# A change to a kernel

A Trainium2 kernel in Tile for eight cores. Each change is traced through the code before it is run; then its result is given, and at the end why.

## The inputs

From the reference program:

~~~python
D_MODEL = 1024
BATCH = 1
SEQ = 256
DEPTH = 1
NSA_HEADS = 8
NSA_KV_GROUPS = 2
NSA_HPG = NSA_HEADS // NSA_KV_GROUPS
NSA_HEAD_DIM = 64
NSA_WIDTH = NSA_HEADS * NSA_HEAD_DIM
NSA_KV_WIDTH = NSA_KV_GROUPS * NSA_HEAD_DIM
CMP_BLK = 32
CMP_STRIDE = 16
CMP_HID = 256
SEL_BLK = 64
N_SEL = 16
WINDOW = 512
Q_BLK = 128
ROPE_THETA = 10000.0
GDN_HEADS = 4
GDN_HEAD_DIM = 128
GDN_WIDTH = GDN_HEADS * GDN_HEAD_DIM
CONV_K = 4
GDN_CHUNK = 64
MIX_WIDTH = NSA_WIDTH + GDN_WIDTH
IN_SPLITS = (NSA_WIDTH, 6 * NSA_KV_WIDTH, 3 * NSA_HEADS, 3 * GDN_WIDTH, GDN_WIDTH, GDN_HEADS, GDN_HEADS)
IN_COLS = NSA_WIDTH + 6 * NSA_KV_WIDTH + 3 * NSA_HEADS + 4 * GDN_WIDTH + 2 * GDN_HEADS
PEER_HEADS = 8
PEER_TOPK = 16
N_KEYS = 128
N_EXPERTS = N_KEYS * N_KEYS
PEER_DKEY = 256
PEER_TBLK = 128
NEG_INF = -1e30
FORCE = 1e4
kernel_name = 'hybrid_nsa_gdn_peer'
_drawn_inputs = setup_float32
def setup_float32(seed: int = 0) -> dict:
    key = jax.random.key(0)
    ks = jax.random.split(key, 20)
    f32 = jnp.float32
    nrm = lambda k, shape, s: jax.random.normal(k, shape, f32) * s
    dt = jnp.exp(jax.random.uniform(ks[10], (DEPTH, GDN_HEADS), f32, math.log(1e-3), math.log(1e-1)))
    return {
        'x': nrm(ks[0], (BATCH, SEQ, D_MODEL), 1.0),
        'attn_norm': 1.0 + nrm(ks[1], (DEPTH, D_MODEL), 0.02),
        'w_in': nrm(ks[2], (DEPTH, D_MODEL, IN_COLS), D_MODEL ** -0.5),
        'nsa_q_gain': 1.0 + nrm(ks[3], (DEPTH, NSA_HEAD_DIM), 0.02),
        'nsa_k_gain': 1.0 + nrm(ks[4], (DEPTH, 3, NSA_HEAD_DIM), 0.02),
        'cmp_pos': nrm(ks[5], (DEPTH, 2, CMP_BLK, NSA_HEAD_DIM), 0.1),
        'cmp_w1': nrm(ks[6], (DEPTH, 2, CMP_BLK * NSA_HEAD_DIM, CMP_HID), (CMP_BLK * NSA_HEAD_DIM) ** -0.5),
        'cmp_w2': nrm(ks[7], (DEPTH, 2, CMP_HID, NSA_HEAD_DIM), CMP_HID ** -0.5),
        'gdn_conv': nrm(ks[8], (DEPTH, CONV_K, 3 * GDN_WIDTH), CONV_K ** -0.5),
        'gdn_a_log': jnp.log(jax.random.uniform(ks[9], (DEPTH, GDN_HEADS), f32, 1.0, 16.0)),
        'gdn_dt_bias': dt + jnp.log(-jnp.expm1(-dt)),
        'gdn_out_gain': 1.0 + nrm(ks[11], (DEPTH, GDN_HEAD_DIM), 0.02),
        'w_out': nrm(ks[12], (DEPTH, MIX_WIDTH, D_MODEL), MIX_WIDTH ** -0.5),
        'ffn_norm': 1.0 + nrm(ks[13], (DEPTH, D_MODEL), 0.02),
        'peer_w_query': nrm(ks[14], (DEPTH, D_MODEL, PEER_HEADS * PEER_DKEY), D_MODEL ** -0.5),
        'peer_subkeys': nrm(ks[15], (DEPTH, 2, N_KEYS, PEER_DKEY // 2), (PEER_DKEY // 2) ** -0.5),
        'peer_u': nrm(ks[16], (DEPTH, N_EXPERTS, D_MODEL), D_MODEL ** -0.5),
        'peer_v': nrm(ks[17], (DEPTH, N_EXPERTS, D_MODEL), 0.5),
    }
def setup_float32(seed=0):
    import zlib
    import numpy as np
    out = dict(_drawn_inputs(seed))
    spreads = {}
    factors = {'nsa_q_gain': 4.114, 'nsa_k_gain': 4.711}
    for name, (base, spread) in spreads.items():
        noise = np.random.default_rng([zlib.crc32(name.encode()), seed]).standard_normal(out[name].shape)
        drawn = base * np.exp(spread * noise) if base else spread * noise
        out[name] = jnp.asarray(drawn.astype(out[name].dtype))
    for name, factor in factors.items():
        out[name] = (out[name] * factor).astype(out[name].dtype)
    return out
def setup_inputs():
    return {k: jnp.asarray(v).astype(jnp.bfloat16) for k, v in setup_float32(0).items()}
~~~

## The kernel

This version passes the check below. Parts that the changes do not touch are left out, as marked.

~~~python
import contextlib
import math
import ml_dtypes
import numpy as np
import concourse.bass as bass
from concourse import mybir
F32 = mybir.dt.float32
BF = mybir.dt.bfloat16
F32R = mybir.dt.float32r
U16 = mybir.dt.uint16
ACT = mybir.ActivationFunctionType
ALU = mybir.AluOpType
AX = mybir.AxisListType
GROUPS = [list(range(8))]
# ... lines 15 to 22 left out
def _constants():
    p = np.arange(128)
    i, j = p[None, :], p[:, None]
    f = {}
    f["ident"] = (i == j).astype(np.float32)
    f["utri"] = (j <= i).astype(np.float32)
    pos = np.arange(256, dtype=np.float64)
    inv = np.exp(-math.log(10000.0) * 2.0 * np.arange(32) / 64)
    ang = pos[:, None] * inv[None]
    cs, sn = np.cos(ang), np.sin(ang)
    f["cos"] = np.concatenate([cs, cs], 1).reshape(2, 128, 64).transpose(1, 0, 2).reshape(128, 128)
    f["sin"] = np.concatenate([sn, sn], 1).reshape(2, 128, 64).transpose(1, 0, 2).reshape(128, 128)
    cend = np.minimum(p * 16 + 31, 255)
    f["ccos"] = np.concatenate([cs[cend], cs[cend]], 1)
    f["csin"] = np.concatenate([sn[cend], sn[cend]], 1)
    f["anyc"] = np.stack([(p >= 31), np.ones(128)], 1).astype(np.float32)
    a = {"ident": f["ident"], "ones": np.ones((128, 128))}
    b = {}
    b["mstu"] = np.where(i > j, 0.0, NEG)
    b["mstl"] = np.where(i < j, 0.0, -NEG)
    b["minc"] = np.where(i >= j, 0.0, NEG)
    b["zero"] = np.zeros((128, 128))
    b["mcau"] = np.where(i <= j, 0.0, NEG)
    n = np.arange(16)
    for tt in range(2):
        b["mc%d" % tt] = np.where((n[None] * 16 + 31 <= tt * 128 + p[:, None]) & (n[None] < 15), 0.0, NEG)
# ... lines 49 to 56 stand in the diff
            off[k] = (at, at + v.shape[1])
            at += v.shape[1]
# ... lines 59 to 72 stand in the diff
        keep = {"ca", "cb", "cf", "wsel", "xsel", "wq", "skn", "ogf", "gfb", "mixT", "mixA", "x2A0", "x2A1", "sA", "pay", "sqx",
                "sS_", "skT", "onr", "eps", "resid", "mhalf"}
        pools = [tc.sbuf_pool(name="pb", bufs=1)]
        phase = [pools[0].__enter__()]
        banks = {"a": 3, "n": 2, "g": 1, "u": 2}
        def T(shape, dt, name, tag=None):
            pool = sb if name in keep or tag in ("g8", "ut") else phase[-1]
            if tag is None:
                return pool.tile(shape, dt, name=name)
            if tag == "t1":
                return pool.tile(shape, dt, name=name, bufs=2)
            return pool.tile(shape, dt, name=name, tag="tag_" + tag, bufs=tags[tag])
        def PS(tag, dt=F32):
            return psp.tile([128, 512 if dt == F32 else 1024], dt, name="b" + tag, tag=tag, bufs=banks[tag])
        def bc(col, n):
            return col.to_broadcast([128, n])
        def bmid(m, a):
            return m.rearrange("p (x b) -> p x b", x=1).to_broadcast([m.shape[0], a, m.shape[1]])
        def bin_(m, b):
            return m.rearrange("p (a x) -> p a x", x=1).to_broadcast([m.shape[0], m.shape[1], b])
        SC.preload_act_table_set("silu_and_others")
        pid = SY.partition_id()
# ... lines 95 to 98 left out
        for tt in range(2):
            SY.dma_start(out=xt[:, tt, :], in_=xsrc[:, tt, :])
        ca = T(list(aarr.shape), BF, "ca")
        SC.dma_start(out=ca[:], in_=adram[:])
        gn = T([8, 2, 128], BF, "gn")
        SC.dma_start(out=gn[:, 0, :], in_=ins["attn_norm"][0].rearrange("(k p) -> k p", p=128))
# ... lines 105 to 107 left out
        def wl(dst, at, n):
            SY.dma_start(out=dst, in_=w_in[:, :, bass.ds(at, n)])
# ... lines 110 to 112 left out
        cf = T(list(farr.shape), F32, "cf")
        cb = T(list(barr.shape), BF, "cb")
# ... lines 115 to 119 left out
        SY.dma_start(out=cwn[:, 0, :], in_=conv[:, bass.ds(hd * 128 + 512, 128)])
        SY.dma_start(out=cwn[:, 1, :], in_=conv[:, bass.ds(hd * 128, 128)])
        wl(Wc[:, :, 256:384], hd * 128 + 1304, 128)
        SY.dma_start(out=cwn[:, 2, 0:64], in_=conv[:, bass.ds(pid * 64 + 1024, 64)])
        SY.dma_start(out=cwn[:, 2, 64:128], in_=conv[:, bass.ds(oth * 64 + 1024, 64)])
        wl(Wt[:, :, 192:193], hd + 3352, 1)
        wl(Wt[:, :, 193:194], hd + 3356, 1)
        SY.dma_start(out=hb[:, 0:1], in_=ins["gdn_dt_bias"][0:1, bass.ds(hd, 1)].to_broadcast([128, 1]))
        SY.dma_start(out=hb[:, 1:2], in_=ins["gdn_a_log"][0:1, bass.ds(hd, 1)].to_broadcast([128, 1]))
        SY.dma_start(out=cf[:], in_=fdram[:])
        SY.dma_start(out=cb[:], in_=bdram[:])
# ... lines 131 to 137 left out
        SY.dma_start(out=qkg[:, 0, :], in_=ins["nsa_q_gain"][0:1, :].to_broadcast([128, 64]))
        SY.dma_start(out=qkg[:, 1, :], in_=ins["nsa_k_gain"][0, 1:2, :].to_broadcast([128, 64]))
        SY.dma_start(out=qkg[:, 2, :], in_=ins["nsa_k_gain"][0, 2:3, :].to_broadcast([128, 64]))
        SY.dma_start(out=kcg[:], in_=ins["nsa_k_gain"][0, 0:1, :].to_broadcast([128, 64]))
        SY.dma_start(out=cpos[:], in_=ins["cmp_pos"][0].rearrange("j i d -> i j d"))
        for jj in range(2):
            src = ins["cmp_w1"][0, jj].rearrange("(i d) h -> d i h", d=64)
            for h in range(2):
                SY.dma_start(out=w1[h][jj * 64 : jj * 64 + 64], in_=src[:, h * 16 : h * 16 + 16, :])
# ... lines 147 to 152 left out
        A = {k: ca[:, a:e] for k, (a, e) in aoff.items()}
        B = {k: cb[:, a:e] for k, (a, e) in boff.items()}
        Fc = {k: cf[:, a:e] for k, (a, e) in foff.items()}
        idb, onesb, idf = A["ident"], A["ones"], Fc["ident"]
        w2b = T([128, 2, 2, 64], BF, "w2b")
        for jj in range(2):
            SY.dma_start(out=w2b[:, jj], in_=ins["cmp_w2"][0, jj].rearrange("(h p) d -> p h d", p=128))
        skn = T([128, 2, 128], BF, "skn")
        SY.dma_start(out=skn[:], in_=ins["peer_subkeys"][0].rearrange("j n d -> n j d"))
        SY.dma_start(out=ogb[64:128, :], in_=ins["gdn_out_gain"][0].rearrange("(p o) -> p o", o=1)[bass.ds((pid % 2) * 64, 64), :])
        SY.dma_start(out=gfb[:], in_=ins["ffn_norm"][0].rearrange("(p o) -> p o", o=1)[bass.ds(pid * 128, 128), :])
        usrc = ins["peer_u"][0].rearrange("(q i p) d -> q p i d", i=4, p=128)
        vsrc = ins["peer_v"][0].rearrange("(q i p) d -> q p i d", i=4, p=128)
# ... lines 166 to 172 stand in the diff
        wq = T([128, 8, 256], BF, "wq")
        wsrc = ins["w_out"][0].rearrange("(s r p) d -> s p r d", s=2, p=64)
        load_uv(u_nat, usrc, "u", 0)
        for h in range(2):
            SY.dma_start(out=wsel[h * 64 : h * 64 + 64], in_=wsrc[h][:, :, bass.ds(pid * 128, 128)])
        SY.dma_start(out=xsel[:], in_=xsrc[:, :, bass.ds(pid * 128, 128)])
        SY.dma_start(out=wq[:], in_=ins["peer_w_query"][0].rearrange("(k p) c -> p k c", p=128))
        for q in range(1, 4):
            load_uv(u_nat, usrc, "u", q)
        uT = [T([128, 8, 512], BF, "uT%d" % q, "ut") for q in range(4)]
# ... lines 183 to 185 left out
        GP.memset(eps[:], 1e-6)
        onec = T([128, 1], F32, "onec")
        GP.memset(onec[:], 1.0)
        mhalf = T([128, 2], F32, "mhalf")
        GP.memset(mhalf[:], -0.5)
        yy = T([128, 2, 128], BF, "yy")
        GP.memset(yy[:], 0.0)
        xc = T([128, 3, 260], F32R, "xc", "sh3")
        zf = T([128, 4], F32, "zf")
        GP.memset(zf[:], 0.0)
        for m in range(3):
            GP.tensor_copy(xc[:, m, 0:4], zf[:])
# ... lines 198 to 200 left out
        def weave(*gens):
            live = [[next(g), i, g] for i, g in enumerate(gens)]
            while live:
                live.sort(key=lambda e: e[:2])
                e = live[0]
                try:
                    e[0] = max(e[0], next(e[2]))
                except StopIteration:
                    live.pop(0)
# ... lines 210 to 223 left out
        def heat(count):
            pw = PS("n")
            for _ in range(2 * count):
                mm(pw[:, 0:256], lhsT=warm[:, 0:128], rhs=warm[:], start=True, stop=True)
        heat(5)
        for tt in range(2):
            SC.activation(junk[:], xt[:, tt, :], ACT.Square, accum_out=ss[:, tt : tt + 1])
            for k in range(8):
                PE.transpose(xp(k)[:, tt * 128 : tt * 128 + 128], xt[:, tt, k * 128 : k * 128 + 128], idb)
            if tt == 0:
                p = PS("g", BF)
                PE.transpose(p[:, 0:8], gn[:, 0, :], idb[0:8, 0:8])
                DVE.tensor_copy(cols[:, 0:8], p[:, 0:8])
            DVE.tensor_scalar(ss[:, tt : tt + 1], ss[:, tt : tt + 1], 1.0 / 1024, 1e-6, ALU.mult, ALU.add)
            GP.tensor_tensor(r[:, tt : tt + 1], ss[:, tt : tt + 1], mhalf[:, tt : tt + 1], ALU.pow)
        for k in range(4):
            SC.activation(xgh[:, k, :], xp(k), ACT.Copy, scale=ga32[:, k : k + 1])
            DVE.tensor_scalar(xgh[:, k + 4, :], xp(k + 4), ga32[:, k + 4 : k + 5], None, ALU.mult)
        for tt in range(2):
            DVE.tensor_scalar(dgh[:, tt, :], idb, r[:, tt : tt + 1], None, ALU.mult)
            DVE.scalar_tensor_tensor(dgl[:, tt, :], idb, r[:, tt : tt + 1], dgh[:, tt, :], ALU.mult, ALU.subtract)
# ... lines 245 to 253 left out
        def widen(m):
            (GP if m else DVE).tensor_tensor(dgw[:, m * 4 : m * 4 + 4, :], bmid(idb, 4), bin_(cw[:, m * 4 : m * 4 + 4], 128), ALU.mult)
# ... lines 256 to 260 left out
        def lows():
            for k in range(8):
                yield (18.6, 19.0, 19.7, 20.3, 20.6, 23.1, 23.5, 24.3)[k]
                DVE.scalar_tensor_tensor(xgl[:, k, :], xp(k), ga32[:, k : k + 1], xgh[:, k, :], ALU.mult, ALU.subtract)
        chan_proj(0)
        p = PS("g", BF)
        for m in range(3):
            PE.transpose(p[:, 4 * m : 4 * m + 4], cwn[:, m, :], idb[0:4, 0:4])
# ... lines 269 to 272 left out
        for s, dg in enumerate((dgh, dgl)):
            mm(pr[:, 0:256], lhsT=onesb, rhs=dg[:].rearrange("p a b -> p (a b)"), start=s == 0, stop=s == 1)
        SC.activation(rbc[:], pr[:, 0:256], ACT.Copy)
# ... lines 276 to 285 left out
        SC.preload_act_table_set("natural_log_exp_and_others")
# ... lines 287 to 292 left out
        onr = T([128, 128], F32R, "onr")
        GP.tensor_copy(onr[:], onesb)
        def quad(ps):
            return ps[:].rearrange("p (a c b) -> p a c b", a=2, c=2)
        def values():
            yield 20.5
            chan.append(PS("n")[:, 0:256])
            chan_proj(2)
            heat(2)
            yield 21.5
            DVE.tensor_tensor(xc[:, 2, 3:259], chan[2], rbc[:], ALU.mult)
            yield 24.8
            p = conv4(2)
            sv = T([128, 384], F32, "sv", "n15")
            xv = T([128, 384], F32, "xv", "n15")
            yield 25.2
            DVE.tensor_scalar(sv[:, 0:256], p[:, 0:256], -85.0, None, ALU.max)
            SC.activation(xv[:, 0:256], p[:, 0:256], ACT.Copy)
            yield 27.0
            SC.activation(sv[:, 0:256], sv[:, 0:256], ACT.Exp, scale=-1.0)
            yield 27.7
            SC.activation(sv[:, 0:256], sv[:, 0:256], ACT.Ln, bias=onec[:])
            yield 28.25
            SC.activation(sv[:, 0:256], sv[:, 0:256], ACT.Exp, scale=-1.0)
            GP.tensor_tensor(vT[:], sv[:, 0:256], xv[:, 0:256], ALU.mult)
        def gdn():
# ... lines 319 to 389 left out
            Ad, X, Al = [], [], []
# ... lines 391 to 430 left out
            R = [X[c][:, :, 1, :] for c in range(2)]
# ... lines 432 to 487 left out
        def turned():
            yield 28.7
            sc3 = yy_["sc3"]
            pt = PS("g", BF)
            for c in range(2):
                c_ = slice(c * 128, c * 128 + 128)
                PE.transpose(pt[:, c_], kq[:, 0, c_], idb)
                PE.transpose(pt[:, 256 + c * 128 : 384 + c * 128], vT[:, c_], idb)
            for at, e, dst, a, s in ((29.05, DVE, vb[:, 0, :], 256, 2), (29.55, SC, kb1[:], 128, 1), (30.15, SC, kd0[:], 0, 0), (30.65, DVE, vb[:, 1, :], 384, 3)):
                yield at
                if e is SC:
                    SC.activation(dst, pt[:, a : a + 128], ACT.Copy, scale=sc3[:, s : s + 1])
                else:
                    DVE.tensor_scalar(dst, pt[:, a : a + 128], sc3[:, s : s + 1], None, ALU.mult)
        def gdn_tail():
            yield 35.8
            po2, os_ = yy_["po2"], yy_["os"]
            for c in range(2):
                DVE.scalar_tensor_tensor(yy[:, c, 64:128], po2[c][:, 0:64], os_[:, c : c + 1], gz[:, c, :], ALU.mult, ALU.mult)
            DVE.tensor_copy(ogf[64:128, 0:1], ogb[64:128, :])
            DVE.tensor_copy(ogf[:, 1:2], gfb[:])
            yield 36.4
            py = PS("a", BF)
            for c in range(2):
                PE.transpose(py[:, c * 128 : c * 128 + 128], yy[:, c, :], idb)
            SC.activation(mixT[64:128, :], py[64:128, 0:256], ACT.Copy, scale=ogf[64:128, 0:1])
        def u_tile(i, eng=None):
            p = PS("u", BF)
            p3 = p[:].rearrange("p (k e) -> p k e", k=8)
            for k in range(8):
                PE.transpose(p3[:, k, :], u_nat[i // 4][:, i % 4, k * 128 : k * 128 + 128], idb)
            o = uT[i // 4][:, :, (i % 4) * 128 : (i % 4) * 128 + 128]
            if (eng or (DVE, SC)[i % 2]) is SC:
                SC.activation(o, p3, ACT.Copy)
            else:
                DVE.tensor_copy(o, p3)
        hx = T([128, 4, 15], F32, "hx")
        hg = T([128, 4, 15], F32, "hg")
        h2_ = T([128, 4, 15], F32, "h2_")
# ... lines 527 to 576 left out
        def compress_k():
# ... lines 578 to 616 left out
            DVE.tensor_tensor(kcr[0:15, 32:64], kcy[0:15, 0, 32:64], kcy[0:15, 1, 0:32], ALU.add)
            DVE.tensor_scalar(dk[0:15, 0:15], idf[0:15, 0:15], kss[0:15, :], None, ALU.mult)
# ... lines 619 to 625 left out
            for tt in range(2):
                mm(pc3[:, tt, 0:15], lhsT=qT[:, tt * 128 : tt * 128 + 128], rhs=kcT[:, 0:15], start=True, stop=False)
                mm(pc3[:, tt, 0:15], lhsT=idb, rhs=B["mc%d" % tt][:, 0:15], start=False, stop=True)
            yield 35.7
            DVE.tensor_reduce(nm[:, :, 2], pc3[:, :, 0:15], AX.X, ALU.max, negate=True)
# ... lines 631 to 640 left out
            for tt in range(2):
                PE.transpose(pct[0:15, tt * 128 : tt * 128 + 128], Pcb[:, tt, 0:15], idb)
            yield 37.7
            DVE.tensor_copy(pcT[0:15].rearrange("p a b -> p (a b)"), pct[0:15, 0:256])
        def compress_v():
            yield 31.3
            ph = PS("u")
            for g in range(4):
                yield 31.3 + 0.45 * g
                hidden(ph, 1, g // 2, g % 2)
            yield 33.6
            gelu(ph, 1)
            yield 34.4
            gelu2(1)
            yield 35.3
            pc = second(1)
            yield 36.2
            SC.activation(vc[0:15, :], pc[0:15, 0:64], ACT.Copy)
# ... lines 659 to 661 left out
        def gates():
            yield 29.5
            pz = PS("u")
            for tt in range(2):
                for k in range(8):
                    if k % 4 == 0:
                        yield 29.6 + 0.8 * tt + 0.1 * k
                    mm(pz[:, tt * 195 : tt * 195 + 195], lhsT=xgh[:, k, tt * 128 : tt * 128 + 128], rhs=Wt[:, k, 194:389], start=k == 0, stop=k == 7)
            yield 31.1
            SC.activation(tok[:, 0, 194:389], pz[:, 0:195], ACT.Copy, scale=r[:, 0:1])
            DVE.tensor_scalar(tok[:, 1, 194:389], pz[:, 195:390], r[:, 1:2], None, ALU.mult)
            yield 31.6
            SC.activation(sg[:], tok[:, :, 194:261], ACT.Exp, scale=-1.0)
            DVE.tensor_scalar(sg[:], sg[:], 1e37, None, ALU.min)
            yield 32.2
            SC.activation(sg[:], sg[:], ACT.Ln, bias=onec[:])
            SC.activation(sg[:], sg[:], ACT.Exp, scale=-1.0)
            GP.tensor_tensor(gz[:], sg[:, :, 3:67], tok[:, :, 197:261], ALU.mult)
            GP.tensor_copy(vsw[:].rearrange("p t a d -> p t (a d)"), tok[:, :, 261:389])
        def attend():
            GP.tensor_scalar(qkg[:, 0, :], qkg[:, 0, :], 0.125, None, ALU.mult)
            for tt in range(2):
                for nm_, dst in (("cos", cosg), ("sin", sing)):
                    GP.tensor_tensor(dst[:, tt], bmid(Fc[nm_][:, tt * 64 : tt * 64 + 64], 3), qkg[:], ALU.mult)
            ptok = [PS("n"), PS("n")]
            for tt in range(2):
                t_ = slice(tt * 128, tt * 128 + 128)
# ... lines 689 to 696 left out
            SC.activation(tok[:, 0, 0:192], ptok[0][:, 0:192], ACT.Copy, scale=r[:, 0:1])
            SC.activation(sqt[:, 0], tok[:, 0, 0:192], ACT.Square)
            yield 29.8
            DVE.tensor_scalar(tok[:, 1, 0:192], ptok[1][:, 0:192], r[:, 1:2], None, ALU.mult)
            SC.activation(sqt[:, 1], tok[:, 1, 0:192], ACT.Square)
            DVE.tensor_reduce(ms[:], sqt[:].rearrange("p t (a d) -> p t a d", a=3), AX.X, ALU.add)
            yield 30.5
            SC.activation(ms[:], ms[:], ACT.Ln, scale=1.0 / 64, bias=eps[:])
            SC.activation(ms[:], ms[:], ACT.Exp, scale=-0.5)
# ... lines 706 to 715 left out
            DVE.tensor_tensor(half(rp, 0), half(yc, 0), half(ys, 1), ALU.subtract)
            DVE.tensor_tensor(half(rp, 1), half(yc, 1), half(ys, 0), ALU.add)
            yield 32.0
            DVE.tensor_tensor(rp[:].rearrange("p t a d -> p (t a) d"), rp[:].rearrange("p t a d -> p (t a) d"), bin_(ms[:].rearrange("p t a -> p (t a)"), 64), ALU.mult)
# ... lines 720 to 723 left out
            for tt in range(2):
                t_ = slice(tt * 128, tt * 128 + 128)
                PE.transpose(pq[0:64, t_], rp[:, tt, 0, :], idf)
                for a in range(2):
                    PE.transpose(pkk3[0:64, a, t_], rp[:, tt, 1 + a, :], idf)
            SC.activation(qT[:], pq[0:64, 0:256], ACT.Copy)
# ... lines 730 to 735 left out
            for tt in (1, 0):
                L = 128 * (tt + 1)
                t_ = slice(tt * 128, tt * 128 + 128)
                s3 = sps[tt][:, 0 : 2 * L].rearrange("p (a l) -> p a l", a=2)
                mm(s3, lhsT=qT[:, t_], rhs=kT[:, :, 0:L], start=True, stop=False)
                mm(s3[:, :, tt * 128 : L], lhsT=idb, rhs=bmid(B["mcau"], 2), start=False, stop=True)
                yield 35.6 - 0.7 * tt
                DVE.tensor_reduce(nm[:, tt, 0:2], s3, AX.X, ALU.max, negate=True)
# ... lines 744 to 746 left out
            for tt in (1, 0):
                L = 128 * (tt + 1)
                yield 36.9 - 0.8 * tt
                DVE.reciprocal(ft[:, tt, 0:2], zs[:, tt, 0:2])
                DVE.tensor_tensor(ft[:, tt, 0:2], ft[:, tt, 0:2], gate[:, tt, 1:3], ALU.mult)
                for a in range(2):
                    DVE.tensor_scalar(Pb[:, tt, a, 0:L], Pf[:, tt, a, 0:L], ft[:, tt, a : a + 1], None, ALU.mult)
                for a in range(2):
                    for b in range(tt + 1):
                        ix = 2 * tt + a * (tt + 1) + b
# ... lines 757 to 762 stand in the diff
                o = pov[0:64, tt * 128 : tt * 128 + 128]
                mm(o, lhsT=vc[0:15, :], rhs=pcT[0:15, tt, :], start=True, stop=False)
                for a in range(2):
                    for b in range(tt + 1):
                        mm(o, lhsT=vsw[:, b, a, :], rhs=pT[:, 2 * tt + a * (tt + 1) + b, :], start=False, stop=(a == 1 and b == tt))
            yield 39.0
            DVE.tensor_copy(mixT[0:64, :], pov[0:64, 0:256])
        skT = T([128, 2, 128], F32, "skT")
        def turns():
# ... lines 772 to 876 stand in the diff
            s2S = T([128, 2, 128], F32, "s2S", "t1")
            for hf in range(2):
                DVE.max(v16[:, hf, 0:8], sS[tt][:, hf, :])
            for hf in range(2):
                DVE.match_replace(s2S[:, hf, :], v16[:, hf, 0:8], sS[tt][:, hf, :], -3e38)
            for hf in range(2):
                DVE.max(v16[:, hf, 8:16], s2S[:, hf, :])
            cand = T([128, 16, 16], F32, "cand", "t1")
            cand2 = T([128, 256], F32, "cand2", "t1")
            ts = T([128, 16], F32, "ts", "t1")
            ti = T([128, 16], U16, "ti", "t1")
            DVE.max_index(i16[:, 0, 0:8], v16[:, 0, 0:8], sS[tt][:, 0, :])
            DVE.tensor_tensor(cand[:], bin_(v16[:, 0], 16), bmid(v16[:, 1], 16), ALU.add)
            DVE.max_index(i16[:, 0, 8:16], v16[:, 0, 8:16], s2S[:, 0, :])
            a, b = cand[:].rearrange("p a b -> p (a b)"), cand2[:]
            DVE.max(ts[:, 0:8], a)
            DVE.max_index(i16[:, 1, 0:8], v16[:, 1, 0:8], sS[tt][:, 1, :])
            DVE.match_replace(b, ts[:, 0:8], a, -3e38)
            DVE.max_index(i16[:, 1, 8:16], v16[:, 1, 8:16], s2S[:, 1, :])
# ... lines 896 to 921 stand in the diff
        def slots(tt):
            psl = PS("u", BF)
            for q in range(3):
                PE.transpose(psl[0:16, q * 128 : q * 128 + 128], pk3[tt][:, q, :], idb)
            slo = T([16, 3, 128], BF, "slo", "t1")
            SC.activation(slo[:].rearrange("p a b -> p (a b)"), psl[0:16, 0:384], ACT.Copy)
# ... lines 928 to 936 stand in the diff
            DVE.tensor_tensor(oh2[tt][:, :, t_], rep[:, :, t_], sl(1), ALU.is_equal)
            DVE.tensor_tensor(oh1[tt][:, :, t_], rep[:, :, t_], sl(0), ALU.is_equal)
            DVE.tensor_tensor(oh1[tt][:, :, t_], oh1[tt][:, :, t_], sl(2), ALU.mult)
        def dense(tt, tq):
            for t4 in range(2):
                pg = PS("n")
                tb = tq * 8 + t4 * 4
                for t1 in range(4):
                    mm(pg[:, t1 * 128 : t1 * 128 + 128], lhsT=oh2[tt][:, :, tb + t1], rhs=oh1[tt][:, :, tb + t1], start=True, stop=True)
                SC.activation(gsd[tt][:].rearrange("p s i t -> p (s i) t")[:, :, tb : tb + 4], pg[:].rearrange("p (t i) -> p i t", t=4), ACT.Copy)
        def exchange(tt):
            g = gin[tt]
            with tc.collective(replica_groups=GROUPS, shared_outs=[g[:]], sems=1, stream="t%d" % tt) as cc:
                inc = cc.remote_dma_broadcast_einops(
# ... lines 951 to 979 stand in the diff
            DVE.tensor_copy(part[:, 4:8, :].rearrange("p a b -> p (a b)"), pout[tt][1][:])
            with tc.collective(replica_groups=GROUPS, shared_outs=[prt[tt][:]], sems=1, stream="t%d" % tt) as cc:
                inc = cc.remote_dma_broadcast_einops(prt[tt][:], part[:], remote_sem=cc.sems[0], rearrange="R p S f -> S p R f")
                cc.wait_inc(cc.sems[0], inc, acquire=[prt[tt][:]])
        def total(tt):
            pf = PS("g")
            for rr in range(8):
                mm(pf[:, 0:128], lhsT=idb, rhs=prt[tt][:, rr, :], start=rr == 0, stop=rr == 7)
            DVE.tensor_tensor(fin[tt][:], pf[:, 0:128], resid[:, tt, :], ALU.add)
            with tc.collective(replica_groups=GROUPS, shared_outs=[res[tt][:]], sems=1, stream="t%d" % tt) as cc:
# ... lines 990 to 1035 stand in the diff
~~~

## The check

Each version is built for the chip and then run in the instruction-level simulator with its race detector on. The run must end, and the outputs must be finite and agree with the reference within bounds. A version can fail by a data race, a semaphore race, a deadlock, NaN or inf, wrong values, a read of memory that it has not written, or a refusal by the build. The simulator fills memory that was never written with NaN and refuses most reads of bytes that still belong to an earlier tile. Tile gives a tile its slot at its first write; tiles of one tag take their slots in the order in which the code first writes them, while other ready work may be reordered; a deadlock over slots is found when the kernel is built.

## Change 1, to the kernel above

~~~diff
--- before.py
+++ after.py
@@ -49,8 +49,7 @@
     b["bd16"] = (i // 16 == j // 16).astype(np.float32)
     for s in (32, 64, 128):
         b["lv%d" % s] = ((i // s == j // s) & (i // (s // 2) < j // (s // 2))).astype(np.float32)
-    b["iota"] = np.broadcast_to(i[:, :16], (128, 16)).astype(np.float32)
-    c = {"rep": np.broadcast_to(np.repeat(p, 16)[None], (128, 2048))}
+    b["iota"] = np.broadcast_to(i, (128, 128)).astype(np.float32)
     def pack(d, dt):
         off, parts, at = {}, [], 0
         for k, v in d.items():
@@ -59,14 +58,14 @@
             parts.append(v.astype(np.float32))
         return off, np.ascontiguousarray(np.concatenate(parts, 1).astype(dt))
     bf = ml_dtypes.bfloat16
-    return pack(f, np.float32), pack(a, bf), pack(b, bf), pack(c, bf)
+    return pack(f, np.float32), pack(a, bf), pack(b, bf)
 def kernel(tc, ins, outs):
     nc = tc.nc
     PE, DVE, SC, GP, SY = nc.tensor, nc.vector, nc.scalar, nc.gpsimd, nc.sync
     out = outs[0]
-    (foff, farr), (aoff, aarr), (boff, barr), (_, rarr) = _constants()
+    (foff, farr), (aoff, aarr), (boff, barr) = _constants()
     fdram, adram = nc.inline_tensor(farr, name="constf"), nc.inline_tensor(aarr, name="consta")
-    bdram, rdram = nc.inline_tensor(barr, name="constb"), nc.inline_tensor(rarr, name="constr")
+    bdram = nc.inline_tensor(barr, name="constb")
     mm = PE.matmul
     with tc.sbuf_pool(name="sb", bufs=1) as sb, tc.psum_pool(name="ps", bufs=1) as psp:
         tags = {"g8": 7, "ut": 4, "x0": 3, "x1": 3, "z0": 2, "z1": 2, "n15": 4, "oh": 2, "gx": 2, "ac": 2, "cf": 2, "pt": 2, "sh1": 1, "sh2": 2, "sh3": 1, "jx": 1}
@@ -166,7 +165,8 @@
         u_nat, v_nat = [], []
         def load_uv(lst, src, name, q):
             t = T([128, 4, 1024], BF, "%s%d" % (name, q), "g8")
-            SY.dma_start(out=t[:], in_=src[q])
+            for h in range(2):
+                SY.dma_start(out=t[:, 2 * h : 2 * h + 2], in_=src[q][:, 2 * h : 2 * h + 2])
             lst.append(t)
         wsel = T([128, 8, 128], BF, "wsel")
         xsel = T([128, 2, 128], BF, "xsel")
@@ -757,6 +757,7 @@
                         PE.transpose(pnt[:, ix * 128 : ix * 128 + 128], Pb[:, tt, a, b * 128 : b * 128 + 128], idb)
             yield 37.6
             SC.activation(pT[:].rearrange("p a b -> p (a b)"), pnt[:, 0:768], ACT.Copy)
+            SC.preload_act_table_set("gelu_apprx_tanh_and_others")
             yield 38.2
             pov = PS("n")
             for tt in range(2):
@@ -772,105 +773,112 @@
             for i in range(3):
                 yield 39.1 + 1.1 * i
                 u_tile(i)
-            yield 42.9
+        def keys_turned():
+            yield 36.0
             p = PS("g", BF)
             for hf in range(2):
                 PE.transpose(p[:, hf * 128 : hf * 128 + 128], skn[:, hf, :], idb)
             SC.activation(skT[:].rearrange("p a b -> p (a b)"), p[:, 0:256], ACT.Copy)
-        weave(lows(), values(), gdn(), compress_k(), compress_v(), gates(), attend(), turned(), gdn_tail(), turns())
-        SC.preload_act_table_set("gelu_apprx_tanh_and_others")
+        weave(lows(), values(), gdn(), compress_k(), compress_v(), gates(), attend(), turned(), gdn_tail(), turns(), keys_turned())
         pools[0].__exit__(None, None, None)
         pools.append(tc.sbuf_pool(name="pd", bufs=1, reuse_waits="tile"))
         phase.append(pools[1].__enter__())
         rep = T([128, 128, 16], BF, "rep")
-        SY.dma_start(out=rep[:].rearrange("p a b -> p (a b)"), in_=rdram[:])
+        GP.tensor_copy(rep[:], bin_(B["iota"], 16))
         mixA = T([128, 8, 256], BF, "mixA")
         with tc.collective(replica_groups=GROUPS, shared_outs=[mixA[:]], sems=1) as cc:
             inc = cc.remote_dma_broadcast_einops(mixA[:], mixT[:], remote_sem=cc.sems[0], repeat="R p t -> S p R t")
             cc.wait_inc(cc.sems[0], inc, acquire=[mixA[:]])
-        for i in range(3, 8):
-            u_tile(i)
         gfs = ogf[:, 1:2]
-        pay = T([128, 2, 256], BF, "pay")
+        pay = [T([128, 256], BF, "pay%d" % tt) for tt in range(2)]
         sqx = T([128, 2, 128], BF, "sqx")
         x2A = [T([128, 8, 256], BF, "x2A%d" % tt) for tt in range(2)]
         sA = T([128, 8, 2], F32, "sA")
-        px = [PS("a"), PS("a")]
-        pss = PS("g")
-        tiles = [slice(0, 128), slice(128, 256)]
-        for tt in range(2):
-            o = px[tt][:, 0:128]
-            mm(o, lhsT=xsel[:, tt, :], rhs=idb, start=True, stop=False)
-            for k in range(8):
-                mm(o, lhsT=wsel[:, k, :], rhs=mixA[:, k, tiles[tt]], start=False, stop=k == 7)
-            SC.activation(pay[:, tt, 0:128], o, ACT.Copy, scale=gfs)
-            DVE.scalar_tensor_tensor(pay[:, tt, 128:256], o, gfs, pay[:, tt, 0:128], ALU.mult, ALU.subtract)
-        for tt in range(2):
-            SC.activation(sqx[:, tt, :], px[tt][:, 0:128], ACT.Square)
-            mm(pss[:, tt : tt + 1], lhsT=sqx[:, tt, :], rhs=onesb[:, 0:1], start=True, stop=True)
         sS_ = T([128, 2], F32, "sS_")
-        DVE.tensor_copy(sS_[:], pss[:, 0:2])
-        with tc.collective(replica_groups=GROUPS, shared_outs=[x2A[0][:], x2A[1][:], sA[:]], sems=3) as cc:
-            pat = "R p f -> S p R f"
-            i0 = cc.remote_dma_broadcast_einops(x2A[0][:], pay[:, 0, :], remote_sem=cc.sems[0], repeat=pat)
-            i1 = cc.remote_dma_broadcast_einops(x2A[1][:], pay[:, 1, :], remote_sem=cc.sems[1], repeat=pat)
-            i2 = cc.remote_dma_broadcast_einops(sA[:], sS_[:], remote_sem=cc.sems[2], repeat=pat)
-            cc.wait_inc(cc.sems[0], i0, acquire=[x2A[0][:]])
-            cc.wait_inc(cc.sems[1], i1, acquire=[x2A[1][:]])
-            cc.wait_inc(cc.sems[2], i2, acquire=[sA[:]])
         resid = T([128, 2, 128], F32, "resid")
-        p = PS("a")
-        for tt in range(2):
-            o = p[:, tiles[tt]]
-            mm(o, lhsT=idb, rhs=xsel[:, tt, :], start=True, stop=False)
-            for k in range(8):
-                mm(o, lhsT=mixA[:, k, tiles[tt]], rhs=wsel[:, k, :], start=False, stop=k == 7)
-        SC.activation(resid[:].rearrange("p a b -> p (a b)"), p[:, 0:256], ACT.Copy)
-        for i in range(8, 12):
-            u_tile(i)
-        pqr = [PS("n"), PS("n")]
-        psc, qry, sS = [], [], []
-        def query(tt, hf):
-            for s in range(2):
-                for m in range(8):
-                    mm(pqr[tt][:, tiles[hf]], lhsT=wq[:, m, tiles[hf]], rhs=x2A[tt][:, m, tiles[s]],
-                       start=(m == 0 and s == 0), stop=(m == 7 and s == 1))
-        def scores(tt):
-            qr = T([128, 2, 128], F32, "qry%d" % tt)
-            SC.activation(qr[:].rearrange("p a b -> p (a b)"), pqr[tt][:, 0:256], ACT.Copy)
-            p = PS("a")
-            for hf in range(2):
-                mm(p[:, tiles[hf]], lhsT=qr[:, hf, :], rhs=skT[:, hf, :], start=True, stop=True)
-            a = T([128, 2, 128], F32, "sS%d" % tt)
-            SC.activation(a[:].rearrange("p a b -> p (a b)"), p[:, 0:256], ACT.Copy)
-            sS.append(a)
-        query(0, 0)
-        query(0, 1)
         r2 = T([128, 2], F32, "r2")
-        DVE.tensor_reduce(r2[:], sA[:].rearrange("p r t -> p t r"), AX.X, ALU.add)
-        DVE.tensor_scalar(r2[:], r2[:], 1.0 / 1024, 1e-6, ALU.mult, ALU.add)
-        GP.tensor_tensor(r2[:], r2[:], mhalf[:], ALU.pow)
+        r2h = T([128, 2], F32, "r2h")
         dg2 = T([128, 2, 128], F32R, "dg2")
         r2b = T([128, 2, 128], BF, "r2b")
-        pr2 = PS("g")
-        for tt in range(2):
-            DVE.tensor_scalar(dg2[:, tt, :], idf, r2[:, tt : tt + 1], None, ALU.mult)
-        r2h = T([128, 2], F32, "r2h")
-        DVE.tensor_scalar(r2h[:], r2[:], 0.5, None, ALU.mult)
-        query(1, 0)
-        scores(0)
-        mm(pr2[:, 0:256], lhsT=onr[:], rhs=dg2[:].rearrange("p a b -> p (a b)"), start=True, stop=True)
-        query(1, 1)
-        scores(1)
-        DVE.tensor_copy(r2b[:].rearrange("p a b -> p (a b)"), pr2[:, 0:256])
-        h2 = [T([128, 8, 128], BF, "h2_%d" % tt) for tt in range(2)]
-        def norm2(tt):
-            DVE.tensor_tensor(h2[tt][:], x2A[tt][:, :, 0:128], bmid(r2b[:, tt, :], 8), ALU.mult)
-        io16 = B["iota"]
+        h2 = T([128, 8, 2, 128], BF, "h2")
+        sS = [T([128, 2, 128], F32, "sS%d" % tt) for tt in range(2)]
+        tiles = [slice(0, 128), slice(128, 256)]
+        io16 = B["iota"][:, 0:16]
         pk3 = [T([128, 3, 16], BF, "pk3%d" % tt) for tt in range(2)]
         sli = [T([128, 3, 16], BF, "sli%d" % tt) for tt in range(2)]
         gin = [T([128, 8, 16, 16], BF, "gin%d" % tt) for tt in range(2)]
-        act = [T([128, 16, 128], BF, "act%d" % tt) for tt in range(2)]
+        act = T([128, 2, 16, 128], BF, "act")
+        oh1 = [T([128, 128, 16], BF, "oh1", "oh") for _ in range(2)]
+        oh2 = [T([128, 128, 16], BF, "oh2", "oh") for _ in range(2)]
+        gsd = [T([128, 8, 16, 16], BF, "gsd", "gx") for _ in range(2)]
+        cfe = [T([128, 16, 128], BF, "cfe", "cf") for _ in range(2)]
+        prt = [T([128, 8, 128], BF, "prt%d" % tt) for tt in range(2)]
+        fin = [T([128, 128], BF, "fin%d" % tt) for tt in range(2)]
+        res = [T([128, 8, 128], BF, "res%d" % tt) for tt in range(2)]
+        od = out[0].rearrange("(t p) (r c) -> p t r c", p=128, r=8)
+        pout, mid = {}, {}
+        def scores():
+            yield 61.8
+            px = [PS("a"), PS("a")]
+            for tt in range(2):
+                o = px[tt][:, 0:128]
+                mm(o, lhsT=xsel[:, tt, :], rhs=idb, start=True, stop=False)
+                for k in range(8):
+                    mm(o, lhsT=wsel[:, k, :], rhs=mixA[:, k, tiles[tt]], start=False, stop=k == 7)
+                SC.activation(pay[tt][:, 0:128], o, ACT.Copy, scale=gfs)
+                DVE.scalar_tensor_tensor(pay[tt][:, 128:256], o, gfs, pay[tt][:, 0:128], ALU.mult, ALU.subtract)
+            yield 63.6
+            pss = PS("g")
+            for tt in range(2):
+                SC.activation(sqx[:, tt, :], px[tt][:, 0:128], ACT.Square)
+                mm(pss[:, tt : tt + 1], lhsT=sqx[:, tt, :], rhs=onesb[:, 0:1], start=True, stop=True)
+            DVE.tensor_copy(sS_[:], pss[:, 0:2])
+            with tc.collective(replica_groups=GROUPS, shared_outs=[x2A[0][:], x2A[1][:], sA[:]], sems=3) as cc:
+                pat = "R p f -> S p R f"
+                i0 = cc.remote_dma_broadcast_einops(x2A[0][:], pay[0][:], remote_sem=cc.sems[0], repeat=pat)
+                i1 = cc.remote_dma_broadcast_einops(x2A[1][:], pay[1][:], remote_sem=cc.sems[1], repeat=pat)
+                i2 = cc.remote_dma_broadcast_einops(sA[:], sS_[:], remote_sem=cc.sems[2], repeat=pat)
+                cc.wait_inc(cc.sems[0], i0, acquire=[x2A[0][:]])
+                cc.wait_inc(cc.sems[1], i1, acquire=[x2A[1][:]])
+                cc.wait_inc(cc.sems[2], i2, acquire=[sA[:]])
+            yield 64.3
+            p = PS("a")
+            for tt in range(2):
+                o = p[:, tiles[tt]]
+                mm(o, lhsT=idb, rhs=xsel[:, tt, :], start=True, stop=False)
+                for k in range(8):
+                    mm(o, lhsT=mixA[:, k, tiles[tt]], rhs=wsel[:, k, :], start=False, stop=k == 7)
+            SC.activation(resid[:].rearrange("p a b -> p (a b)"), p[:, 0:256], ACT.Copy)
+            for tt in range(2):
+                yield 66.5 + 3.2 * tt
+                pqr = PS("n")
+                for hf in range(2):
+                    for s in range(2):
+                        for m in range(8):
+                            mm(pqr[:, tiles[hf]], lhsT=wq[:, m, tiles[hf]], rhs=x2A[tt][:, m, tiles[s]],
+                               start=(m == 0 and s == 0), stop=(m == 7 and s == 1))
+                qr = T([128, 2, 128], F32, "qry%d" % tt)
+                yield 68.7 + 3.2 * tt
+                SC.activation(qr[:].rearrange("p a b -> p (a b)"), pqr[:, 0:256], ACT.Copy)
+                p = PS("a")
+                for hf in range(2):
+                    mm(p[:, tiles[hf]], lhsT=qr[:, hf, :], rhs=skT[:, hf, :], start=True, stop=True)
+                yield 69.75 + 3.2 * tt
+                SC.activation(sS[tt][:].rearrange("p a b -> p (a b)"), p[:, 0:256], ACT.Copy)
+        def norm():
+            yield 68.0
+            DVE.tensor_reduce(r2[:], sA[:].rearrange("p r t -> p t r"), AX.X, ALU.add)
+            DVE.tensor_scalar(r2[:], r2[:], 1.0 / 1024, 1e-6, ALU.mult, ALU.add)
+            GP.tensor_tensor(r2[:], r2[:], mhalf[:], ALU.pow)
+            for tt in range(2):
+                DVE.tensor_scalar(dg2[:, tt, :], idf, r2[:, tt : tt + 1], None, ALU.mult)
+            DVE.tensor_scalar(r2h[:], r2[:], 0.5, None, ALU.mult)
+            yield 69.6
+            pr2 = PS("g")
+            mm(pr2[:, 0:256], lhsT=onr[:], rhs=dg2[:].rearrange("p a b -> p (a b)"), start=True, stop=True)
+            SC.activation(r2b[:].rearrange("p a b -> p (a b)"), pr2[:, 0:256], ACT.Copy)
+            for tt in range(2):
+                GP.tensor_tensor(h2[:, :, tt, :], x2A[tt][:, :, 0:128], bmid(r2b[:, tt, :], 8), ALU.mult)
         def topk(tt):
             v16 = T([128, 2, 16], F32, "v16", "t1")
             i16 = T([128, 2, 16], U16, "i16", "t1")
@@ -896,26 +904,29 @@
             DVE.max(ts[:, 8:16], b)
             DVE.max_index(ti[:, 0:8], ts[:, 0:8], a)
             th = T([128, 16], F32, "th", "t1")
-            gt = T([128, 16], F32, "gt", "t1")
-            gs = T([128, 1], F32, "gs", "t1")
             DVE.tensor_scalar(th[:], ts[:], ts[:, 0:1], r2h[:, tt : tt + 1], ALU.subtract, ALU.mult)
             DVE.max_index(ti[:, 8:16], ts[:, 8:16], b)
             SC.activation(th[:], th[:], ACT.Tanh)
+            mid[tt] = (th, ti, i16)
+        def topk2(tt):
+            th, ti, i16 = mid[tt]
+            gt = T([128, 16], F32, "gt", "t1")
+            gs = T([128, 1], F32, "gs", "t1")
             tab = T([128, 2, 16], U16, "tab", "t1")
             ib = T([128, 2, 16], BF, "ib", "t1")
             DVE.tensor_copy(ib[:], i16[:])
             DVE.tensor_scalar(tab[:, 0], ti[:], 4, None, ALU.logical_shift_right)
             DVE.tensor_scalar(tab[:, 1], ti[:], 15, None, ALU.bitwise_and)
             ei = T([128, 2, 16, 16], BF, "ei", "t1")
+            for hf in range(2):
+                DVE.tensor_tensor(ei[:, hf], bin_(tab[:, hf], 16), bmid(io16, 16), ALU.is_equal)
             DVE.tensor_scalar(gt[:], th[:], -1.0, 1.0, ALU.mult, ALU.add)
             for hf in range(2):
-                DVE.tensor_tensor(ei[:, hf], bin_(tab[:, hf], 16), bmid(io16, 16), ALU.is_equal)
+                DVE.tensor_tensor(ei[:, hf], ei[:, hf], bmid(ib[:, hf], 16), ALU.mult)
             DVE.reciprocal(gt[:], gt[:])
-            for hf in range(2):
-                DVE.tensor_tensor(ei[:, hf], ei[:, hf], bmid(ib[:, hf], 16), ALU.mult)
-            DVE.scalar_tensor_tensor(gt[:], th[:], 1.0, gt[:], ALU.add, ALU.mult)
             with nc.allow_low_precision("integers below 128 are exact"):
                 DVE.tensor_reduce(pk3[tt][:, 0:2, :], ei[:], AX.X, ALU.add)
+            DVE.scalar_tensor_tensor(gt[:], th[:], 1.0, gt[:], ALU.add, ALU.mult)
             DVE.tensor_reduce(gs[:], gt[:], AX.X, ALU.add)
             DVE.reciprocal(gs[:], gs[:])
             DVE.tensor_scalar(pk3[tt][:, 2, :], gt[:], gs[:], None, ALU.mult)
@@ -928,9 +939,6 @@
             with tc.collective(replica_groups=GROUPS, shared_outs=[sli[tt][:]], sems=1, stream="t%d" % tt) as cc:
                 inc = cc.remote_dma_broadcast_einops(sli[tt][:], slo[:], remote_sem=cc.sems[0], rearrange="R k q (S c) -> S (R k) q c")
                 cc.wait_inc(cc.sems[0], inc, acquire=[sli[tt][:]])
-        oh1 = [T([128, 128, 16], BF, "oh1", "oh") for _ in range(2)]
-        oh2 = [T([128, 128, 16], BF, "oh2", "oh") for _ in range(2)]
-        gsd = [T([128, 8, 16, 16], BF, "gsd", "gx") for _ in range(2)]
         def onehot(tt, tq):
             t_ = slice(tq * 8, tq * 8 + 8)
             sl = lambda q: bmid(sli[tt][:, q, t_], 128)
@@ -951,29 +959,72 @@
                     g[:].rearrange("p r i t -> p r (i t)"), gsd[tt][:].rearrange("p s i t -> p s (i t)"),
                     remote_sem=cc.sems[0], rearrange="R p S f -> S p R f")
                 cc.wait_inc(cc.sems[0], inc, acquire=[g[:]])
-        def up(tt, q):
+        def chosen():
+            yield 70.1
+            topk(0)
+            yield 74.2
+            topk2(0)
+            yield 77.2
+            slots(0)
+            topk(1)
+            yield 80.7
+            onehot(0, 0)
+            yield 82.5
+            dense(0, 0)
+            onehot(0, 1)
+            yield 84.4
+            dense(0, 1)
+            exchange(0)
+            topk2(1)
+            yield 88.3
+            slots(1)
+            for q in range(4):
+                coef(0, q)
+            yield 91.5
+            onehot(1, 0)
+            yield 93.3
+            dense(1, 0)
+            onehot(1, 1)
+            yield 95.2
+            dense(1, 1)
+            exchange(1)
+            yield 97.5
+            for q in range(4):
+                coef(1, q)
+        def up(q, ah):
             p = PS("a")
-            for a in range(4):
+            p4 = p[:].rearrange("p (a t c) -> p a t c", a=2, t=2)
+            for a in range(2):
+                a_ = slice((ah * 2 + a) * 128, (ah * 2 + a) * 128 + 128)
                 for k in range(8):
-                    mm(p[:, a * 128 : a * 128 + 128], lhsT=uT[q][:, k, a * 128 : a * 128 + 128], rhs=h2[tt][:, k, :], start=k == 0, stop=k == 7)
-            SC.activation(act[tt][:, q * 4 : q * 4 + 4, :].rearrange("p a b -> p (a b)"), p[:], ACT.Gelu_apprx_tanh)
-        cfe = [T([128, 16, 128], BF, "cfe", "cf") for _ in range(2)]
-        pout = {}
+                    mm(p4[:, a], lhsT=uT[q][:, k, a_], rhs=h2[:, k], start=k == 0, stop=k == 7)
+            i = q * 4 + ah * 2
+            SC.activation(act[:, :, i : i + 2, :].rearrange("p t i c -> p i t c"), p4, ACT.Gelu_apprx_tanh)
+        def experts():
+            for i in range(3, 5):
+                yield 58.9 + 0.1 * i
+                u_tile(i)
+            for i in range(5, 8):
+                yield 64.6 + 0.1 * i
+                u_tile(i)
+            for i in range(8, 12):
+                yield 72.5 + 0.01 * i
+                u_tile(i, SC)
+            for j in range(8):
+                yield 74.6 + 2.1 * j
+                up(j // 2, j % 2)
+                if j in (1, 2, 3, 4):
+                    yield 74.6 + 2.1 * j + 1.7
+                    u_tile(11 + j, SC)
         def coef(tt, q):
             i_ = slice(q * 4, q * 4 + 4)
             split = lambda x: x.rearrange("p i (r t) -> p i r t", r=8)
-            DVE.tensor_tensor(split(cfe[tt][:, i_, :]), split(act[tt][:, i_, :]), gin[tt][:, :, i_, :].rearrange("p r i t -> p i r t"), ALU.mult)
+            DVE.tensor_tensor(split(cfe[tt][:, i_, :]), split(act[:, tt, i_, :]), gin[tt][:, :, i_, :].rearrange("p r i t -> p i r t"), ALU.mult)
         def down(tt, i):
             if i == 0:
                 pout[tt] = [PS("a"), PS("a" if tt == 0 else "n")]
             for dh in range(2):
                 mm(pout[tt][dh][:], lhsT=cfe[tt][:, i, :], rhs=v_nat[i // 4][:, i % 4, dh * 512 : dh * 512 + 512], start=i == 0, stop=i == 15)
-        od = out[0].rearrange("(t p) (r c) -> p t r c", p=128, r=8)
-        prt, fin, res = {}, {}, {}
-        for tt in range(2):
-            prt[tt] = T([128, 8, 128], BF, "prt%d" % tt)
-            fin[tt] = T([128, 128], BF, "fin%d" % tt)
-            res[tt] = T([128, 8, 128], BF, "res%d" % tt)
         def scatter(tt):
             part = T([128, 8, 128], BF, "part", "pt")
             SC.activation(part[:, 0:4, :].rearrange("p a b -> p (a b)"), pout[tt][0][:], ACT.Copy)
@@ -990,46 +1041,19 @@
                 inc = cc.remote_dma_broadcast_einops(res[tt][:], fin[tt][:], remote_sem=cc.sems[0], repeat="R p f -> S p R f")
                 cc.wait_inc(cc.sems[0], inc, acquire=[res[tt][:]])
             SY.dma_start(out=od[:, tt], in_=res[tt][:])
-        norm2(0)
-        topk(0)
-        for i in range(12, 16):
-            u_tile(i, SC)
-        for q in range(3):
-            up(0, q)
-        slots(0)
-        norm2(1)
-        topk(1)
-        up(0, 3)
-        up(1, 0)
-        up(1, 1)
-        slots(1)
-        onehot(0, 0)
-        onehot(0, 1)
-        dense(0, 0)
-        up(1, 2)
-        dense(0, 1)
-        exchange(0)
-        up(1, 3)
-        onehot(1, 0)
-        onehot(1, 1)
-        for q in range(4):
-            coef(0, q)
-        for i in range(4):
-            down(0, i)
-        dense(1, 0)
-        dense(1, 1)
-        exchange(1)
-        for i in range(4, 16):
-            down(0, i)
-        for q in range(4):
-            coef(1, q)
-        scatter(0)
-        for i in range(10):
-            down(1, i)
-        total(0)
-        for i in range(10, 16):
-            down(1, i)
-        scatter(1)
-        total(1)
+        def mixed():
+            for i in range(16):
+                yield 91.6 + 0.53 * i
+                down(0, i)
+            yield 100.2
+            scatter(0)
+            for i in range(16):
+                yield 100.4 + 0.53 * i
+                down(1, i)
+                if i == 10:
+                    total(0)
+            scatter(1)
+            total(1)
+        weave(scores(), norm(), chosen(), experts(), mixed())
         order.__exit__(None, None, None)
         pools[1].__exit__(None, None, None)
~~~

### Trace

Step 1. Hunks in order.
- `b["iota"]` widens from 16 to 128 columns, and constant pack `c` goes, with `rdram`.
- `load_uv` splits one load into two DMAs over halves of dimension 1, tag `g8`.
- `attend` gets the Gelu table preload after the `pT` copy.
- `keys_turned` becomes its own generator at 36.0 (PSUM `g`, writes `skT`). The late preload goes.
- `rep` is filled by a GpSimd copy from `iota` instead of a DMA.
- `pay` becomes two tiles. `h2` merges to [128,8,2,128] and `act` to [128,2,16,128]. `oh1`, `oh2`, `gsd`, `cfe`, `prt`, `fin`, `res` are allocated earlier.
- The straight-line second half becomes generators `scores`, `norm`, `chosen`, `experts`, `mixed` under `weave`. `topk` splits into `topk` and `topk2` through `mid`.
- `up(q, ah)` now handles both token tiles and two expert tiles per call. `coef` reads `act[:, tt, i_, :]`.

Step 2. `rep`. `GP.tensor_copy(rep[:], bin_(B["iota"], 16))`: `bin_` makes [128,128,16] from the [128,128] slice, and `rep` is [128,128,16] with value a at [p,a,b]. The old source, `np.repeat(p, 16)`, holds the same. Both operands are in SBUF, which GpSimd can reach. `io16 = B["iota"][:, 0:16]` keeps values 0 to 15 for `topk2`. The values match.

Step 3. `load_uv`. h=0 covers indices 0:2 and h=1 covers 2:4 on both sides, so all four blocks of `src[q]` land. Nothing is left unwritten.

Step 4. `keys_turned`. `skn` is loaded before the weave and `idb` is ready. `skT` is written at 36.0 and read by `scores` in the second weave. The `g` tag has one bank; `turned` takes one at 28.7, whose last printed read is at 30.65, before 36.0. Other uses of `g` in the left-out lines cannot be checked here.

Step 5. How `weave` orders code. `live = [[next(g), i, g] ...]` runs each generator to its first yield; then the smallest (time, index) entry runs to its next yield, with `e[0] = max(e[0], next(e[2]))`. So Python emission order follows the yielded times, and Tile takes dependences from emission order. Every read must therefore be emitted after its writer.

Step 6. `scores` against `norm`. The collective writing `x2A` and `sA` is emitted after 63.6. `norm` reads `sA` at 68.0, and the `h2` multiply comes after 69.6. Queries for tt=0 run at 66.5. Times for tt=1 are 69.7 (raised to 69.75), 71.9 and 72.95. `sS[0]` is written at 69.75 and `topk(0)` runs at 70.1. `sS[1]` is written at 72.95 and `topk(1)` runs at 77.2. `r2h`, read in `topk`, is written at 68.0. All of these follow their writers.

Step 7. `up`. `p4` views 512 columns as (2,2,128). `p4[:, a]` is 256 columns, and `h2[:, k]` is [128,2,128], also 256. Group a=1 opens with a start flag only after group a=0 has finished its eight matmuls in that bank. The PSUM page says `first_mm` clears bits and not data, so the first half survives. The slice `a_` names tile `q*4+ah*2+a`, and `i = q*4+ah*2` agrees. The shape [128,2,2,128] matches after the rearrange.

Step 8. `uT` before `up`. Tiles 0 to 2 come from `turns`, 3 to 7 before 65.4, and 8 to 11 by 72.61. Tiles 12, 13, 14, 15 follow j = 1, 2, 3, 4, the last at 74.6+8.4+1.7 = 84.7. The first `up` with q=3 is j=6. Closed by `u_tile(11 + j, SC)`.

Step 9. `act` before `coef`. Are all eight `up` calls emitted before `coef(0, 0..3)`? The times of `yield 74.6 + 2.1 * j` are:
- j=0: 74.6
- j=1: 76.7
- j=4: 83.0
- j=5: 85.1
- j=6: 87.2
- j=7: 89.3

`chosen` resumes from `yield 88.3` and runs `slots(1)` and then `for q in range(4): coef(0, q)` without a yield until 91.5. When `chosen` holds 88.3, `experts` has run j=6 at 87.2 and holds 89.3; `mixed` holds 91.6, and `scores` and `norm` are finished. The smallest entry is 88.3, so `chosen` goes first.

Step 10. What `coef(0, q)` reads. `i_ = slice(q*4, q*4+4)`:
- q=0 reads act 0:4, written by j=0,1.
- q=2 reads 8:12, written by j=4,5 (83.0, 85.1).
- q=3 reads 12:16. Rows 12:14 come from j=6 at 87.2. Rows 14:16 come from `up(3, 1)`, i = 3*4+2 = 14, at 89.3.

So `coef(0, 3)` is emitted before the only writer of `act[:, 0, 14:16, :]`. That is 2*128 bf16 values per partition with no prior write.

Step 11. Can anything rescue the read? `act` is a single tile in pool `pd` with no memset in the printed code, and every write to it is in `up`. With no earlier writer there is no read-after-write edge; the later `up(3, 1)` instead waits for `coef(0, 3)` as write-after-read. Reordering of ready work cannot put the write first. The slot's bytes are either fresh NaN or leftovers from `pb` tiles. Either way the read hits bytes this tile never wrote, on every schedule.

Step 12. Remaining places. `coef(1, q)` at 97.5 follows 89.3. `gin[0]` is exchanged after 84.4 and read at 88.3. `onehot(0,0)` at 80.7 follows `slots(0)` at 77.2, and `onehot(1,0)` at 91.5 follows `slots(1)`. `down(0,0)` is at 91.6, after `cfe[0]`. `total(0)` runs at i=10, after `scatter(0)` at 100.2. `down(1,0)` is at 100.4, after `coef(1)`. `pout[0]` takes two `a` banks after the last `up` has taken its own. `mid[tt]` is set in `topk` before `topk2`. Nothing earlier in the run stands out as faulty.

Step 13. Weighing. One fault is certain on every schedule: `coef(0, 3)` reads `act[:, 0, 14:16, :]` before `up(3, 1)` writes it, since 88.3 is less than 89.3. The values would go on to `cfe` and the output as NaN or stale data, but the first thing met is the unwritten read itself. The forecast is a failure as a read of memory not yet written.

Verdict before the run: it reads memory that it has not written, or goes out of bounds (chance of passing: 4 in 100).

### Result

The version read memory that it had not written, or went out of bounds.

~~~text
concourse.bass_interp.WorkerFailure: Worker process crashed during simulation: 1 (exit code 1), 3 (exit code 1), 4 (exit code 1), 5 (exit code 1), 6 (exit code 1), 7 (exit code 1)
Worker 1 raised RuntimeError: Attempt to read data for sbuf tensor act_1075 (id: 179) accessed memory that's potentially conflicting with
- xin_378 (line 83, id: 88)
(The other workers' errors are in this exception's `raised`, and on stderr.)
~~~

## Trying a fix

Steps 9 to 11 found it: `coef(0, 3)` at 88.3 precedes `up(3, 1)` at 89.3, so rows 14:16 of `act_1075` still belong to `xin_378`, as worker 1 reports. The repair must emit `coef` after that `up` and before `down(0, 0)` at 91.6.

~~~diff
--- before.py
+++ after.py
@@ -979,4 +979,5 @@
             yield 88.3
             slots(1)
+            yield 89.4
             for q in range(4):
                 coef(0, q)
~~~

At 89.4 `experts` has already emitted its last `up` from 89.3, so all sixteen rows of `act` have a writer and the read gets its dependence. `down(0, 0)` at 91.6 still follows `cfe[0]`. No tile or PSUM bank is added, and `coef(1, q)` at 97.5 needs no change. The remaining risk is a fault hidden behind the first, in the rewoven collectives or in slot order, which the printed times do not suggest. Chance of passing: 84 in 100.

The patched version passed the check.

The run confirms that emitting all four `coef(0, q)` calls after 89.3 is enough in the simulator; the patched version was not run on a chip. Worker 1's message names only the tiles `act_1075` and `xin_378`; that the read is the one in `coef(0, 3)`, of rows 14:16, follows from the printed times, and the passing run bears it out. The patch cures the fault and keeps the change. It gives up the earlier place of `coef(0, 0)` to `coef(0, 2)`, whose rows were already written. "must emit `coef` after that `up` and before `down(0, 0)`" is too wide: of the four `coef(0, q)` calls only `coef(0, 3)` needs that `up`, and its rows are first read by `down(0, 12)`.

## Why change 1 failed

Tile takes dependences from emission order, and `weave` sets that order by resuming the generator with the smallest yielded time. A write emitted after a read can never supply it. Before the change, straight-line order protected these lines: `up(0, 3)` stood before every `coef(0, q)`. On a chip (not run), the failing program as emitted would multiply leftover bytes into `cfe` and spoil the output.

The trace in hindsight. The forecast was right. Steps 9 and 10 hold and decided it.

Of the two cases in step 11, "fresh NaN or leftovers", the message settles leftovers. The owner's name is not in the printed code, so only the message shows it. The doubt of step 4 about other uses of tag `g` rested on left-out lines; the failing version has those lines too and reached the simulator, so its build had found no deadlock over slots there.

To carry over. When straight-line code becomes generators merged by yielded times, list for each consumer the keys of all its producers in other generators, the last loop trip included and each key as raised by `max`. Check that each is below the consumer's own key, or equal to it with a lower generator index, because emission order fixes the dependences.
